# A change to a kernel

A Trainium2 kernel in Tile. Each change is traced through the code before it is run; then its result is given, and at the end why.

## The inputs

From the reference program:

~~~python
D_MODEL = 1024
BATCH = 1
SEQ = 256
DEPTH = 2
HEAD_DIM = 64
A_HEADS = 4
IDX_HEADS = 8
IDX_DIM = 64
DSA_TOPK_MAX = 256
DSA_IDX_SCALE = (IDX_HEADS ** -0.5) * (IDX_DIM ** -0.5)
B_HEADS = 4
MOBA_BLOCK = 256
MOBA_TOPK = 3
MOBA_Q_CHUNK = 64
C_HEADS = 8
Q_BLOCK = 128
D_FF = 2816
ROPE_THETA = 10000.0
RMS_EPS = 1e-6
A_WIDTH = A_HEADS * HEAD_DIM
B_WIDTH = B_HEADS * HEAD_DIM
C_WIDTH = C_HEADS * HEAD_DIM
MIX_WIDTH = A_WIDTH + B_WIDTH + C_WIDTH
IN_SIZES = (A_WIDTH, HEAD_DIM, HEAD_DIM, IDX_HEADS * IDX_DIM, IDX_DIM, IDX_HEADS,
            B_WIDTH, B_WIDTH, B_WIDTH,
            C_WIDTH, C_WIDTH, C_WIDTH, C_HEADS, C_WIDTH)
IN_WIDTH = sum(IN_SIZES)
kernel_name = "hybrid_dsa_moba_fox_macaron"
_drawn_inputs = setup_inputs
def setup_inputs(seed: int = 0) -> dict:
    key = jax.random.key(seed)
    ks = jax.random.split(key, 24)
    def w(k, shape, fan_in):
        return jax.random.normal(k, shape, jnp.float32) * (fan_in ** -0.5)
    def gain(k, shape):
        return 1.0 + 0.05 * jax.random.normal(k, shape, jnp.float32)
    return {
        "x": jax.random.normal(ks[0], (BATCH, SEQ, D_MODEL), jnp.float32),
        "ffn1_norm": gain(ks[1], (DEPTH, D_MODEL)),
        "ffn1_w_gate": w(ks[2], (DEPTH, D_MODEL, D_FF), D_MODEL),
        "ffn1_w_up": w(ks[3], (DEPTH, D_MODEL, D_FF), D_MODEL),
        "ffn1_w_down": w(ks[4], (DEPTH, D_FF, D_MODEL), D_FF),
        "mix_norm": gain(ks[5], (DEPTH, D_MODEL)),
        "w_in": w(ks[6], (DEPTH, D_MODEL, IN_WIDTH), D_MODEL),
        "forget_bias": jax.random.uniform(ks[7], (DEPTH, C_HEADS), jnp.float32, 1.0, 4.0),
        "a_q_norm": gain(ks[8], (DEPTH, HEAD_DIM)),
        "a_k_norm": gain(ks[9], (DEPTH, HEAD_DIM)),
        "b_q_norm": gain(ks[10], (DEPTH, HEAD_DIM)),
        "b_k_norm": gain(ks[11], (DEPTH, HEAD_DIM)),
        "c_q_norm": gain(ks[12], (DEPTH, HEAD_DIM)),
        "c_k_norm": gain(ks[13], (DEPTH, HEAD_DIM)),
        "w_out": w(ks[14], (DEPTH, MIX_WIDTH, D_MODEL), MIX_WIDTH),
        "ffn2_norm": gain(ks[15], (DEPTH, D_MODEL)),
        "ffn2_w_gate": w(ks[16], (DEPTH, D_MODEL, D_FF), D_MODEL),
        "ffn2_w_up": w(ks[17], (DEPTH, D_MODEL, D_FF), D_MODEL),
        "ffn2_w_down": w(ks[18], (DEPTH, D_FF, D_MODEL), D_FF),
    }
def setup_inputs(seed=0):
    import zlib
    import numpy as np
    out = dict(_drawn_inputs(seed))
    spreads = {}
    factors = {'a_q_norm': 6.051,
     'a_k_norm': 5.381,
     'b_q_norm': 6.539,
     'b_k_norm': 7.018,
     'c_q_norm': 6.051,
     'c_k_norm': 5.632}
    for name, (base, spread) in spreads.items():
        noise = np.random.default_rng([zlib.crc32(name.encode()), seed]).standard_normal(out[name].shape)
        drawn = base * np.exp(spread * noise) if base else spread * noise
        out[name] = __import__('jax').numpy.asarray(drawn.astype(out[name].dtype))
    for name, factor in factors.items():
        out[name] = (out[name] * factor).astype(out[name].dtype)
    return out
~~~

## The kernel

This version passes the check below. Parts that the changes do not touch are left out, as marked.

~~~python
import itertools
from contextlib import ExitStack
import numpy as np
import concourse.bass as bass
import concourse.tile as tile
from concourse import mybir
from concourse._compat import with_exitstack
F32 = mybir.dt.float32
F32R = mybir.dt.float32r
I32 = mybir.dt.int32
AF = mybir.ActivationFunctionType
ALU = mybir.AluOpType
AX = mybir.AxisListType
PSUM = bass.MemoryType.PSUM
P = 128
S = 256
D = 1024
KT = D // P
DFF = 2816
NF = DFF // P
DEPTH = 2
HD = 64
TOPK = 64
EPS = 1e-6
NEG = -1e30
IDX_SCALE = (8 ** -0.5) * (64 ** -0.5)
RSQRT_MAGIC = 1597463007.0 - (1 << 22) - (1 << 30)
RAW_BUFS = 5
SPLIT_BUFS = 8
HID_BUFS = 6
DOWN_LAG = 4
OUT_TAIL = 3
HALVES_AHEAD = 2
WARM = 6
# ... lines 35 to 47 stand in the diff
    ("iq", [(384, 512, 0)]),
    ("ib", [(896, 328, 0), (3272, 8, 328)]),
    ("b", [(1224, 512, 0)]),
    ("a", [(0, 384, 0)]),
    ("ck", [(2248, 512, 0)]),
    ("cq", [(1736, 512, 0)]),
    ("cv", [(2760, 512, 0)]),
    ("cg", [(3280, 512, 0)]),
]
OUT_ORDER = [2, 3, 0, 1, 4, 5, 6, 7]
class Weights:
    def __init__(self, tc, raw_pool, split_pool):
        self.nc = tc.nc
        self.raw_pool, self.split_pool = raw_pool, split_pool
        self.raws, self.units = [], []
        self.raw_tiles, self.split_tiles, self.srcs = {}, {}, {}
# ... lines 64 to 66 left out
    def add_raw(self, shape, parts):
        self.raws.append((shape, parts))
        self.left.append(0)
        return len(self.raws) - 1
    def add_unit(self, raw, view, n, shape):
        self.units.append((raw, view, n, shape))
        self.left[raw] += 1
    def issue(self):
        while self.n_dma < len(self.raws) and self.n_dma < self.n_raw_done + RAW_BUFS:
            shape, parts = self.raws[self.n_dma]
            n = shape[0] * shape[1]
            t = self.raw_pool.tile([P, 2048], F32, name="raw", tag="raw")
            self.raw_tiles[self.n_dma] = t[:, :n].rearrange("p (a b) -> p a b", a=shape[0])
            if self.n_dma >= self.by_hand:
                for i in range(len(parts)):
                    self.load(self.n_dma, i)
            self.n_dma += 1
    def load(self, raw, i):
        at, src = self.raws[raw][1][i]
        self.nc.sync.dma_start(self.raw_tiles[raw][at], src)
    def pump(self, count=1, low=None):
        for _ in range(count):
# ... lines 89 to 94 left out
    def high_tiles(self):
        raw, view, n, shape = self.units[self.n_split]
        src = view(self.raw_tiles[raw])
        h = self.split_pool.tile([P, 1024], F32R, name="wh", tag="wh")
        l = self.split_pool.tile([P, 1024], F32R, name="wl", tag="wl")
        hv = h[:, :n].rearrange("p (a b) -> p a b", a=shape)
        lv = l[:, :n].rearrange("p (a b) -> p a b", a=shape)
        self.split_tiles[self.n_split] = (hv, lv)
        self.srcs[self.n_split] = src
        self.n_split += 1
        return src, hv, lv
    def high(self):
        src, hv, _ = self.high_tiles()
        self.nc.scalar.copy(hv, src)
    def low(self, engine=None):
        hv, lv = self.split_tiles[self.n_low]
        (engine or self.nc.vector).tensor_tensor(lv, self.srcs[self.n_low], hv.bitcast(F32), op=ALU.subtract)
        self.low_done()
    def low_done(self):
        del self.srcs[self.n_low]
# ... lines 115 to 120 left out
    def take(self):
        while self.n_low <= self.n_used:
            self.low()
        r = self.split_tiles.pop(self.n_used)
        self.n_used += 1
        return r
@with_exitstack
def kernel_body(ctx: ExitStack, tc: tile.TileContext, x, ffn1_norm, ffn1_w_gate, ffn1_w_up, ffn1_w_down,
                      mix_norm, w_in, forget_bias, a_q_norm, a_k_norm, b_q_norm, b_k_norm, c_q_norm, c_k_norm,
                      w_out, ffn2_norm, ffn2_w_gate, ffn2_w_up, ffn2_w_down, const, out):
    nc = tc.nc
    cp = ctx.enter_context(tc.tile_pool(name="cp", bufs=1))
    raw_pool = ctx.enter_context(tc.tile_pool(name="raw", bufs=RAW_BUFS))
    split_pool = ctx.enter_context(tc.tile_pool(name="split", bufs=SPLIT_BUFS))
    xp = ctx.enter_context(tc.tile_pool(name="xp", bufs=1))
    hp = ctx.enter_context(tc.tile_pool(name="hp", bufs=HID_BUFS))
    tp = ctx.enter_context(tc.tile_pool(name="tp", bufs=9))
# ... lines 138 to 148 stand in the diff
    cst = cp.tile([P, 644], F32, name="cst")
    ident = cp.tile([P, P], F32, name="ident")
    rows, more_rows = tmp(P)[:16], tmp(P)[:32]
    gT = cp.tile([P, 48], F32, name="gT")
    def load_gains(to, g, eng):
        eng.dma_start(to, g.rearrange("l (k p) -> (l k) p", p=P))
    def turn_gains():
        ps = bank("gu")
        T.transpose(ps[:, :16], rows, ident[:16, :16])
        V.tensor_copy(gT[:, 0:16], ps[:, :16])
    ones = cp.tile([P, P], F32, name="ones")
    G.memset(ones, 1.0)
    minus_half = cp.tile([P, 32], F32, name="minus_half")
    G.memset(minus_half, -0.5)
    G.affine_select(out=ident, in_=ones, pattern=[[-1, P]], compare_op=ALU.is_equal, fill=0.0, base=0,
                    channel_multiplier=1)
    def load_x(mp):
        cols = slice(256 * mp, 256 * mp + 256)
        nc.sync.dma_start(trunk[:, :, cols], x[0].rearrange("(t p) d -> p t d", p=P)[:, :, cols])
    load_x(0)
    load_gains(rows, ffn1_norm, nc.scalar)
    A.activation(tmp(P), ones, AF.Exp)
    def head_gains(l):
        gb = at.tile([P, 6, HD], F32, name="gb", tag="sg")
        for i, g in enumerate((a_q_norm, a_k_norm, b_q_norm, b_k_norm, c_q_norm, c_k_norm)):
            nc.sync.dma_start(gb[:, i], bass.AP(tensor=g.tensor, offset=g.offset + l * HD, ap=[[0, P], [1, HD]]))
        return gb
    W = Weights(tc, raw_pool, split_pool)
    def add_ffn(wg, wu, wd, first=False):
        gsrc, usrc, dsrc = (w.rearrange("(k p) c -> p k c", p=P) for w in (wg, wu, wd))
        rid = {}
        def half(kind, i):
            j = i // 2
            if (kind, j) not in rid:
                if kind == "d":
                    rid[kind, j] = W.add_raw((2, D), [(np.s_[:], dsrc[:, 2 * j:2 * j + 2, :])])
                else:
                    src = gsrc if kind == "g" else usrc
                    src = src[:, :, 256 * j:256 * j + 256]
# ... lines 188 to 211 left out
        for _, cols in CHUNKS:
# ... lines 213 to 235 left out
    for mp in range(2, 4):
        load_x(mp)
    for i in range(2):
        W.load(i, 2)
    load_gains(more_rows[0:16], mix_norm, nc.sync)
    load_gains(more_rows[16:32], ffn2_norm, nc.sync)
# ... lines 242 to 255 left out
    cqa = [at.tile([P, 8, HD], F32, name=f"cqa{t}", tag=f"cqa{t}") for t in range(2)]
    cka = [at.tile([P, 8, HD], F32, name=f"cka{t}", tag=f"cka{t}") for t in range(2)]
    va = [at.tile([P, 8, HD], F32, name=f"va{t}", tag=f"va{t}") for t in range(2)]
    head_of = cp.tile([P, 4, P], F32R, name="head_of")
    lf = at.tile([P, 2, 4, 32], F32, name="lf", tag="lf")
    vA = [at.tile([P, HD], F32, name=f"vA{t}", tag=f"vA{t}") for t in range(2)]
    vB = [at.tile([P, 4, HD], F32, name=f"vB{t}", tag=f"vB{t}") for t in range(2)]
    G.memset(lf, 0.0)
    def mm(o, l, r, start, stop):
        T.matmul(o, l, r, start=start, stop=stop, skip_group_check=True)
    def mm3(o, lhs, rhs, start, stop):
        mm(o, lhs[0], rhs[0], start, False)
        mm(o, lhs[0], rhs[1], False, False)
        mm(o, lhs[1], rhs[0], False, stop)
    def rsqrt(dst, src, per, n, tag):
        y = sm.tile([P, 32], F32, name="y_" + tag, tag="y_" + tag, bufs=1)[:, :n]
        V.tensor_scalar(dst, src, per, EPS, op0=ALU.mult, op1=ALU.add)
        G.tensor_tensor(y, dst, minus_half[:, :n], op=ALU.pow)
        return y
    class Norm:
        def __init__(self, which, l):
            self.col = 16 * which + 8 * l
# ... lines 278 to 301 stand in the diff
            A.activation(tmp(512), trunk[:, t, 512 * c:512 * c + 512], AF.Square,
                         accum_out=self.ss[:, 2 * c + t:2 * c + t + 1])
        def sums(self):
            a = sm.tile([P, 2], F32, name="msq", tag="msq")
# ... lines 306 to 320 stand in the diff
            start, stop)
    def residual(q, ps, factor, cols=slice(0, 512)):
        t, c = q % 2, q // 2
        d = trunk[:, t, 512 * c + cols.start:512 * c + cols.stop]
        V.scalar_tensor_tensor(d, ps, factor, d, op0=ALU.mult, op1=ALU.add)
        return d
    def ffn(norm, nxt, aside=None, first=False):
        hid = {}
        def down(k):
            w = W.take()
            for q in range(4):
                tokens(acc[q], q, hid[k], w, k == 0, False)
            del hid[k]
        def finish(ks):
            ws = [(k, W.take()) for k in ks]
            dst = out[0].rearrange("(t p) d -> p t d", p=P)
            for q in range(4):
                for c in ((0, 512),) if q < 3 else ((0, 256), (256, 512)):
                    c = slice(*c)
                    o = bank("gu")[:, :S] if c.start else acc[q][:, c]
                    if c.start:
                        residual(q, acc[q][:, c], 0.25, c)
                    for k, w in ws:
                        tokens(o, q, hid[k], w, c.start > 0 and k == ks[0], k == ks[-1], c)
                    d = residual(q, o, 0.25, c)
                    at = 512 * (q // 2) + c.start
                    nc.sync.dma_start(dst[:, q % 2, at:at + c.stop - c.start], d)
        class Pair:
            def __init__(self, ws=None):
                self.ws = ws or [[[v[:, k] for k in range(KT)] for v in W.take()] for _ in range(2)]
                self.ps = [bank("gu").rearrange("p (a b) -> p a b", a=2) for _ in range(2)]
            def wide(self, ks):
                for w, ps in zip(self.ws, self.ps):
                    for k in ks:
                        mm(ps, w[0][k], norm.x[:, k], k == 0, False)
            def narrow(self, ks):
                for w, ps in zip(self.ws, self.ps):
                    for k in ks:
                        mm(ps[:, 0], w[1][k], norm.h[:, k], False, k == KT - 1)
            def swapped(self, between):
                for w, ps in zip(self.ws, self.ps):
                    for k in range(KT):
                        mm(ps[:, 0], w[1][k], norm.h[:, k], k == 0, False)
# ... lines 364 to 368 left out
            def both(self, ks=range(KT)):
                self.wide(ks)
                self.narrow(ks)
                return self.ps
        def summed(ps):
            o = tmp(S)
            A.copy(o, ps[:, 1])
            V.tensor_tensor(o, ps[:, 0], o, op=ALU.add)
            return o
        def gated(t_):
            V.tensor_tensor(t_, t_, norm.rb, op=ALU.mult)
            th = tmp(S)
            A.activation(th, t_, AF.Tanh, scale=0.5)
            return t_, th
        def hidden(f, t_, th, u, pumps=1):
            late = f >= NF - 2
            V.tensor_tensor(t_, u, t_, op=ALU.mult)
            hh = hp.tile([P, S], F32R, name="hh", tag="hh")
            hl = hp.tile([P, S], F32R, name="hl", tag="hl")
            (V.tensor_copy if late else A.copy)(hh, t_)
            if not late:
                W.pump(pumps)
            V.tensor_tensor(hl, t_, hh.bitcast(F32), op=ALU.subtract)
            if late:
                W.pump(pumps)
            hid[f] = (hh, hl)
        def silu(t_, th):
            V.scalar_tensor_tensor(t_, th, 1.0, t_, op0=ALU.add, op1=ALU.mult)
            V.tensor_tensor(t_, t_, norm.rb, op=ALU.mult)
        def opening():
            low = [W.high_tiles() for _ in range(2)]
            p0, p1 = (Pair([[[v[:, k, f * P:(f + 1) * P] for k in range(4)] for v in (h, l)] for _, h, l in low])
                      for f in range(2))
            def split(i, m, high, E):
                src, h, l = low[i]
                ks = slice(2 * m, 2 * m + 2)
                high(h[:, ks], src[:, ks])
                E.tensor_tensor(l[:, ks], src[:, ks], h[:, ks].bitcast(F32), op=ALU.subtract)
            def wide(i, k):
                for p in (p0, p1):
                    mm(p.ps[i], p.ws[i][0][k], norm.x[:, k], k == 0, False)
# ... lines 410 to 452 stand in the diff
            src, h, _ = W.high_tiles()
            G.tensor_copy(h, src)
            W.high()
            W.low()
            W.low()
            squares(1)
            high = [W.take() for _ in range(2)]
            for f, p in enumerate((p0, p1)):
                for w, u in zip(p.ws, high):
                    for part, v in zip(w, u):
                        part.extend(v[:, k, f * P:(f + 1) * P] for k in range(4))
            return p0, p1
        lo, hi = range(KT // 2), range(KT // 2, KT)
        if first:
            p0, p1 = opening()
        else:
            p0, p1 = Pair(), Pair()
            p0.wide(lo)
            norm.half(1)
            p0.narrow(lo)
            p1.both(lo)
        W.pump()
        norm.sums()
        (g0, u0), (g1, u1) = p0.both(hi), p1.ps
        W.pump()
        g0, u0 = summed(g0), summed(u0)
        W.pump()
        p1.wide(hi)
        norm.broadcast(first)
        p1.narrow(hi)
        W.pump()
        t_, th = gated(g0)
# ... lines 485 to 488 left out
        acc = [bank("acc") for _ in range(4)]
# ... lines 490 to 531 left out
        ks = list(range(NF - DOWN_LAG, NF))
        return tail(acc, hid, ks, 0.25, nxt) if nxt else finish(ks)
    def tail(acc, rhs, ks, factor, make_norm, late=None):
# ... lines 535 to 559 left out
    def mixer_tables(l):
        gb = head_gains(l)
        for i in range(4):
# ... lines 563 to 567 left out
            G.tensor_tensor(tab[:, i, 0], cs[:, :, 0:64], gs, op=ALU.mult)
            G.tensor_tensor(tab[:, i, 1, :, 0:32], cs[:, :, 64:96], gs[:, :, 32:64], op=ALU.mult)
            G.tensor_tensor(tab[:, i, 1, :, 32:64], cs[:, :, 96:128], gs[:, :, 0:32], op=ALU.mult)
        G.tensor_tensor(gc, gb[:, 4], gb[:, 5], op=ALU.mult)
        G.tensor_scalar(gc, gc, HD ** -0.5, None, op0=ALU.mult)
    def mixer(l, norm, nxt):
        side, count = [], itertools.count()
        step = [0]
        def at_step(n, fn):
            side.append((n, next(count), fn))
# ... lines 578 to 584 left out
        def rope(x, ta, tb, E=G):
            n = x.shape[1]
            bc = lambda a: a[:, None, :].to_broadcast([P, n, a.shape[1]])
            b = tp.tile([P, S], F32, name="swapped", tag="swapped", bufs=2)
            b = heads(b[:, :n * HD], n)
            G.tensor_tensor(b[:, :, 0:32], x[:, :, 32:64], bc(tb[:, 0:32]), op=ALU.mult)
            G.tensor_tensor(b[:, :, 32:64], x[:, :, 0:32], bc(tb[:, 32:64]), op=ALU.mult)
            E.tensor_tensor(x, x, bc(ta), op=ALU.mult)
            E.tensor_tensor(x, x, b, op=ALU.add)
        def scale_heads(dst, x, rs):
            n = dst.shape[1]
            wide = x.to_broadcast([P, n, HD]) if x.shape[1] < n else x
            G.tensor_tensor(dst, wide, rs[:, :, None].to_broadcast([P, n, HD]), op=ALU.mult)
        def squares(ps, t, n):
            sq = tmp(64 * n)
            A.activation(sq, ps, AF.Square, scale=norm.r[:, t:t + 1])
            return heads(sq, n)
        def square_sums(ss, sq):
            V.tensor_reduce(ss, sq, axis=AX.X, op=ALU.add)
        def head_rs(ss, n, tag):
            return rsqrt(ss, ss, 1.0 / HD, n, tag)
        def minus(rs, n, tag):
            m = sm.tile([P, 32], F32, name="minus_" + tag, tag="minus_" + tag, bufs=1)[:, :n]
            G.tensor_scalar(m, rs, -1.0, None, op0=ALU.mult)
            return m
# ... lines 610 to 624 stand in the diff
                mm(b[:, cols], q[rows_], k[rows_], start, True)
        st = {}
        def post_iq(ps):
            rot = [[hp.tile([P, S], F32, name="iqr", tag="hl") for _ in range(2)] for t in range(2)]
            for t in range(2):
                for jj in range(2):
                    evac(rot[t][jj], ps[t][:, jj * S:(jj + 1) * S], t)
                    rope(heads(rot[t][jj], 4), cs[:, t, 0:64], cs[:, t, 64:128], V)
            def turn_iq(jj):
                if jj == 0:
                    st["iqT"] = at.tile([P, 4, S], F32, name="iqT", tag="kT")
                pairs_T(st["iqT"][:, 2 * jj:2 * jj + 2], [rot[t][jj] for t in range(2)])
            for jj in range(2):
                at_step(8 + jj, lambda jj=jj: turn_iq(jj))
        def post_ib(ps):
            ss = sm.tile([P, 2, 4], F32, name="ssbq", tag="ss")
            st["iw"] = at.tile([P, 2, 8], F32, name="iw", tag="iw")
# ... lines 642 to 644 left out
            rot = [hp.tile([P, S], F32, name="bqr", tag="hl") for _ in range(2)]
            ikd = [at.tile([P, 2, HD], F32, name=f"ikd{t}", tag=f"kd{t}") for t in range(2)]
# ... lines 647 to 649 left out
            for t in range(2):
                x = small[t][:, None, 0:64]
                rope(x, cs[:, t, 0:64], cs[:, t, 64:128], V)
                V.tensor_copy(ikd[t], x.to_broadcast([P, 2, HD]))
                V.tensor_tensor(fg[:, t], small[t][:, 72:80], fb[:, l], op=ALU.add)
                V.tensor_scalar(st["iw"][:, t], small[t][:, 64:72], IDX_SCALE, None, op0=ALU.mult)
            sq = []
            for t in range(2):
                evac(rot[t], ps[t][:, 72:328], t)
                sq.append(squares(ps[t][:, 72:328], t, 4))
                rope(heads(rot[t], 4), tab[:, 2, 0, t], tab[:, 2, 1, t])
            def bq_norm():
                for t in range(2):
                    square_sums(ss[:, t], sq[t])
                st["rb"] = minus(head_rs(ss.rearrange("p t h -> p (t h)"), 8, "bq"), 8, "b")
            at_step(9, bq_norm)
            def bq_turn():
                st["bqT"] = at.tile([P, 2, S], F32, name="bqT", tag="qs")
                pairs_T(st["bqT"], rot)
            at_step(B_TURN, bq_turn)
            def log_sigmoid():
                A.activation(la, fg, AF.Abs)
                A.activation(la, la, AF.Exp, scale=-1.0)
                A.activation(la, la, AF.Ln, bias=1.0)
                A.activation(small[0][:, 0:1], ones[:, 0:1], AF.Exp)
            at_step(SUMS_STEP - 3, log_sigmoid)
            def forget():
                for t in range(2):
                    V.scalar_tensor_tensor(lf[:, t, :, 0:8], fg[:, t, None, :].to_broadcast([P, 4, 8]), 0.0,
                                           la[:, t, None, :].to_broadcast([P, 4, 8]), op0=ALU.min, op1=ALU.subtract)
            at_step(SUMS_STEP - 2, forget)
            st["ikT"] = at.tile([P, 1, S], F32, name="ikT", tag="ikT")
            at_step(10, lambda: pairs_T(st["ikT"], [d.rearrange("p a b -> p (a b)") for d in ikd]))
# ... lines 683 to 689 stand in the diff
                             st["ikT"][:, 0, :n], i == 0)
                sc = st["score"][t]
                for g, pair in enumerate(bs):
                    rl = [tmp(512) for _ in pair]
                    for r, b in zip(rl, pair):
                        A.activation(r, b, AF.Relu)
                    for i in range(per):
                        for e in range(2):
                            h = 2 * (g * per + i) + e
                            V.scalar_tensor_tensor(sc, rl[e][:, i * n:(i + 1) * n], st["iw"][:, t, h:h + 1],
                                                   st["cmask"][t] if h == 0 else sc, op0=ALU.mult, op1=ALU.add)
            def index_begin():
                st["score"] = [at.tile([P, P * (t + 1)], F32, name=f"score{t}", tag=f"score{t}") for t in range(2)]
                st["cmask"] = [causal[:, 0:P], causal[:, P:]]
# ... lines 704 to 706 left out
            def topk():
                m8 = [sm.tile([P, 8], F32, name="m8", tag="m8") for t in range(2)]
                for t in range(2):
                    V.max(out=m8[t], in_=st["score"][t])
                for t in range(2):
                    V.match_replace(out=st["score"][t], in_to_replace=m8[t], in_values=st["score"][t],
                                    imm_value=-3e38)
            def amask():
                am = at.tile([P, 3 * P], F32, name="amask", tag="amask")
                V.tensor_scalar(am[:, P:2 * P], st["score"][1][:, 0:P], -2e38, None, op0=ALU.is_gt)
                for t in range(2):
                    V.scalar_tensor_tensor(am[:, 2 * t * P:(2 * t + 1) * P], st["score"][t][:, t * P:(t + 1) * P],
                                           -2e38, future, op0=ALU.is_gt, op1=ALU.max)
                V.tensor_scalar(am, am, NEG, None, op0=ALU.mult)
                st["amask"] = am
# ... lines 722 to 724 left out
            def cumsum():
                b = bank("acc")[:, :S]
                mm(b, lf[:, 0].rearrange("p a b -> p (a b)"), tri, True, False)
                mm(b[:, P:], lf[:, 1].rearrange("p a b -> p (a b)"), tri[:, :P], False, True)
                fs = st["fs"] = at.tile([P, S], F32R, name="fs", tag="fs")
                A.activation(fs, b, AF.Copy, scale=-1.0)
# ... lines 731 to 735 left out
        def post_a(ps):
# ... lines 737 to 759 left out
            def a_turn():
                st["aqT"] = at.tile([P, 2, S], F32, name="aqT", tag="qs")
                st["akT"] = at.tile([P, 1, S], F32, name="akT", tag="ikT")
# ... lines 763 to 765 left out
        def post_b(ps):
# ... lines 767 to 781 left out
            def bk_turn():
                st["bkT"] = at.tile([P, 2, S], F32, name="bkT", tag="kT")
# ... lines 784 to 786 left out
            def qk_b(kind, h):
                return st["bqT"][:, h // 2], st["bkT"][:, h // 2]
            run_heads([("B", h) for h in range(4)], qk_b, "acc", lambda i, fn: at_step(B_STEP + i, fn))
        c_ss = at.tile([P, 2, 2, 8], F32, name="c_ss", tag="c_ss")
        def c_sums(i, dst, ps, when):
            sq = []
            for t in range(2):
                evac(dst[t], heads(ps[t], 8), t)
                sq.append(squares(ps[t], t, 8))
# ... lines 796 to 799 left out
        def post_ck(ps):
            c_sums(0, cka, ps, 21)
        def post_cq(ps):
            c_sums(1, cqa, ps, 25)
            for t in range(2):
                q = cqa[t]
                G.tensor_tensor(q, q, gc[:, None, :].to_broadcast([P, 8, HD]), op=ALU.mult)
            def c_norm():
                rs = head_rs(c_ss.rearrange("p i t h -> p (i t h)"), 32, "c")
                for t in range(2):
                    for i, d in enumerate((cka, cqa)):
# ... lines 811 to 815 left out
                evac(va[t], heads(ps[t], 8), t)
        def post_cg(ps):
            hr = sm.tile([P, 2], F32, name="hr", tag="hr")
            V.tensor_scalar(hr, norm.r, 0.5, None, op0=ALU.mult)
            sg = at.tile([P, 2, 512], F32, name="sg", tag="sg")
            for t in range(2):
                A.activation(sg[:, t], ps[t], AF.Tanh, scale=hr[:, t:t + 1])
            st["sg"] = sg
        def run_heads(hs, qk, tag, emit=None):
            pj, pt, op, sums, bs = {}, {}, {}, {}, {}
            blocks = ((slice(0, P), slice(0, P), slice(0, P)), (slice(P, 3 * P), slice(P, S), slice(0, S)))
            def scores(i):
                kind, h = hs[i]
# ... lines 829 to 835 stand in the diff
                for cols, qs, ks in blocks:
                    products(pair, cols, q[:, qs], k[:, ks], kind != "C" and cols.start == 0)
            def masks(i):
                kind, h = hs[i]
                b = bs.pop(i)
                mask = st["amask"] if kind == "A" else causal
                s = tmp(3 * P)
                nm = sm.tile([P, 2], F32, name="nm", tag="nm")
                for t, c in enumerate((slice(0, P), slice(P, 3 * P))):
                    scale = -1.0
                    if kind != "C":
                        col = (5 * t if kind == "A" else 4 * t) + h
                        scale = st["r" + kind.lower()][:, col:col + 1]
                    V.tensor_tensor_reduce(s[:, c], b[:, c], mask[:, c], scale, 3e38, op0=ALU.add, op1=ALU.min,
                                           accum_out=nm[:, t:t + 1])
                pj[i] = (s, nm)
            def exps(i):
                s, nm = pj[i]
                p = pp.tile([P, 3 * P], F32, name="p", tag="p", bufs=P_BUFS)
                sums[i] = sm.tile([P, 2], F32, name="sums", tag="ri", bufs=P_BUFS)
                for t, c in enumerate((slice(0, P), slice(P, 3 * P))):
                    A.activation(p[:, c], s[:, c], AF.Exp, bias=nm[:, t:t + 1], scale=-1.0,
                                 accum_out=sums[i][:, t:t + 1])
                pj[i] = p
            def divide(i):
                p, r = pj[i], sums.pop(i)
                half = (0.5, ALU.mult) if hs[i][0] == "C" else (None,)
                V.reciprocal(r, r)
# ... lines 864 to 895 stand in the diff
                    hl = hp.tile([P, S], F32R, name="ol", tag="hl")
# ... lines 897 to 905 stand in the diff
                              (exps, (0.25, 1.25, 2.8, 2.9)), (divide, (0.9, 1.4, 3.8, 3.9)),
                              (flip, (2.6, 2.7, 5.6, 5.7)), (values, (6.3, 6.3, 6.3, 6.3)), (outT, (6.8, 6.9))):
                for i, when in enumerate(whens):
                    emit(when, lambda fn=fn, i=i: fn(i))
        oT = {}
        posts = dict(iq=post_iq, ib=post_ib, a=post_a, b=post_b, ck=post_ck, cq=post_cq, cv=post_cv, cg=post_cg)
        for name, cols in CHUNKS:
            n = sum(c[1] for c in cols)
            ps = [bank("gu") for _ in range(2)]
            for u in range(4):
                w = W.take()
                for kk in range(2):
                    k = 2 * u + kk
                    for t in range(2):
                        ts = slice(t * P, (t + 1) * P)
                        mm3(ps[t][:, :n], (norm.h[:, k, ts], norm.l[:, k, ts]), [v[:, kk] for v in w],
                            k == 0, k == KT - 1)
                    if name == "iq" and k == 0:
                        norm.half(1)
                if name == "iq" and u == 1:
                    norm.sums()
                step[0] += 1
                run_side()
                W.pump(2 if name == "iq" else 1)
            posts[name](ps)
# ... lines 931 to 936 stand in the diff
            todo += [(j, hf) for j in range(HALVES_AHEAD, 8 - OUT_TAIL) for hf in range(2)]
            w = {}
            for j, hf in todo:
                if hf == 0:
                    w[j] = W.take()
                for q in (2 * hf, 2 * hf + 1):
                    tokens(acc[q], q, oT[OUT_ORDER[j]], w[j], j == 0, False)
                if hf == 1:
                    del w[j]
                    W.pump()
                yield
# ... lines 948 to 973 stand in the diff
                todo[word[0]](int(word[1:] or 0))
        do(AC_ORDER)
        for _ in halves:
            raise AssertionError
        return tail(acc, oT, OUT_ORDER[8 - OUT_TAIL:], 1.0, nxt, do)
    def before_mixer(l):
        if l == 0:
            V.memset(causal[:, P:2 * P], 0.0)
            for t in range(2):
                V.tensor_scalar(causal[:, 2 * t * P:(2 * t + 1) * P], future, NEG, None, op0=ALU.mult)
            A.copy(head_of, cst[:, 640:644, None].to_broadcast([P, 4, P]))
        mixer_tables(l)
    warm = bank("gu")
    def warm_up(n, begin=False):
        for i in range(n):
            mm(warm[:, :P], ones, ones, begin and i == 0, i == n - 1)
    warm_up(WARM, True)
    norm = Norm(0, 0)
    turn_gains()
    for l in range(DEPTH):
        norm = ffn(norm, lambda: Norm(1, l), lambda: before_mixer(l), l == 0)
        norm = mixer(l, norm, lambda: Norm(2, l))
        norm = ffn(norm, (lambda: Norm(0, l + 1)) if l + 1 < DEPTH else None)
# ... lines 997 to 999 left out
def _constants(np):
    inv = (1.0 / np.power(10000.0, np.arange(0, HD, 2, dtype=np.float64) / HD)).astype(np.float32)
    ang = np.arange(S, dtype=np.float32)[:, None] * inv[None, :]
# ... lines 1003 to 1008 left out
def kernel(**inputs):
# ... lines 1010 to 1014 left out
    for name in _INS + ["const"]:
        a = _constants(np) if name == "const" else np.ascontiguousarray(inputs[name])
        arrays[f"in_{name}_dram"] = a
        args.append(nc.dram_tensor(f"in_{name}_dram", a.shape, mybir.dt.from_np(a.dtype),
                                   kind="ExternalInput").ap())
    args.append(nc.dram_tensor("out_0_dram", (1, S, D), F32, kind="ExternalOutput").ap())
# ... lines 1021 to 1024 left out
~~~

## The check

Each version is built for the chip and then run in the instruction-level simulator with its race detector on. The run must end, and the outputs must be finite and agree with the reference within bounds. A version can fail by a data race, a semaphore race, a deadlock, NaN or inf, wrong values, a read of memory that it has not written, or a refusal by the build. The simulator fills memory that was never written with NaN and refuses most reads of bytes that still belong to an earlier tile. Tile gives a tile its slot at its first write; tiles of one tag take their slots in the order in which the code first writes them, while other ready work may be reordered; a deadlock over slots is found when the kernel is built.

## Change 1, to the kernel above

~~~diff
--- before.py
+++ after.py
@@ -35,13 +35,12 @@
 BRIDGE = 3
 P_BUFS = 6
 AC_ORDER = """
-    s0 s2 m0 e0 m1 c0 e1 m2 d0 m3 e2 d1 h h
-    s4 c1 e3 f0 f1 m4 m5 d2 g0 g1 d3 e4 h
-    v1 s6 e5 f2 f3 o0 m6 d4 m7 d5 h
-    v3 e6 o1 f4 f5 e7 s8 h h
-    m8 d6 m9 d7 v5 e8 o2 f6 f7 e9 s10 h h
-    m10 d8 m11 d9 v7 e10 o3 f8 f9 e11 h h
-    d10 d11 v9 o4 f10 f11
+    s0 s2 m0 e0 m1 c0 e1 m2 d0 m3 e2 d1 h h c1 e3 f0 f1 g d2 d3 h
+    s4 v1 m4 m5 e4 o0 h f2 f3 e5 d4 h
+    s6 v3 m6 d5 m7 e6 o1 h f4 f5 e7 d6 h
+    s8 v5 m8 d7 m9 e8 o2 h f6 f7 e9 d8 h
+    s10 v7 m10 d9 m11 e10 o3 f8 f9 e11 d10 h
+    v9 d11 o4 f10 f11
 """
 B_TURN, A_ROPE, B_STEP, A_ROOT, A_TURN, SUMS_STEP = 18, 18, 20, 22, 27, 25.2
 CHUNKS = [
@@ -138,11 +137,30 @@
     sm = ctx.enter_context(tc.tile_pool(name="sm", bufs=4))
     at = ctx.enter_context(tc.tile_pool(name="at", bufs=1))
     pp = ctx.enter_context(tc.tile_pool(name="pp", bufs=4))
-    psum = ctx.enter_context(tc.tile_pool(name="psum", bufs=4, space=PSUM))
+    psum = ctx.enter_context(tc.tile_pool(name="psum", bufs=1, space=PSUM))
     ctx.enter_context(tc.manual_schedule())
     V, A, G, T = nc.vector, nc.scalar, nc.gpsimd, nc.tensor
+    banks = {tag: psum.tile([P, 4, 512], F32, name="ps_" + tag) for tag in ("gu", "acc")}
+    in_turn = dict.fromkeys(banks, 0)
     def bank(tag):
-        return psum.tile([P, 512], F32, name="ps_" + tag, tag=tag)
+        i = in_turn[tag]
+        in_turn[tag] = (i + 1) % 4
+        return banks[tag][:, i]
+    def two(tag):
+        in_turn[tag] += in_turn[tag] % 2
+        i = in_turn[tag] % 4
+        in_turn[tag] = (i + 2) % 4
+        return banks[tag][:, i:i + 2]
+    def turn(ps, i, src):
+        for e in range(2):
+            r = slice(64 * e, 64 * e + 64)
+            T.transpose(ps[:, e, 64 * i:64 * i + 64], src[r], ident[r, r])
+    def turned(ps, i, n=1):
+        ps = ps[:, :, 64 * i:64 * (i + n)]
+        return ps if n == 1 else ps.rearrange("p e (b j) -> p b e j", j=64)
+    def split64(ap):
+        n = ap.shape[1] // P
+        return ap.rearrange("p (e j) -> p e j", e=2) if n == 1 else ap.rearrange("p (b e j) -> p b e j", b=n, e=2)
     def tmp(n):
         return tp.tile([P, 512], F32, name="tmp", tag="tmp")[:, :n]
     trunk = xp.tile([P, 2, D], F32, name="trunk")
@@ -278,24 +296,25 @@
             self.x = xp.tile([P, KT, 2, S], F32R, name="xhl", tag="xhl")
             self.h, self.l = self.x[:, :, 0], self.x[:, :, 1]
             self.ss = sm.tile([P, 4], F32, name="ss4", tag="ss4")
-        def high(self, m, src):
-            A.activation(self.h[:, m], src, AF.Copy, scale=gT[:, self.col + m:self.col + m + 1])
-        def low(self, m, src):
-            V.scalar_tensor_tensor(self.l[:, m], src, gT[:, self.col + m:self.col + m + 1],
-                                   self.h[:, m].bitcast(F32), op0=ALU.mult, op1=ALU.subtract)
-        def turn(self, mp):
-            ps = bank("acc").rearrange("p (m s) -> p m s", m=2)
-            for t in range(2):
-                for i in range(2):
-                    T.transpose(ps[:, i, t * P:(t + 1) * P], trunk[:, t, (2 * mp + i) * P:(2 * mp + i + 1) * P], ident)
+        def turn(self, ms):
+            ps = two("acc")
+            for i, m in enumerate(ms):
+                for t in range(2):
+                    turn(ps, 2 * i + t, trunk[:, t, m * P:(m + 1) * P])
             return ps
+        def parts(self, ms, ps):
+            for i, m in enumerate(ms):
+                A.activation(split64(self.h[:, m]), turned(ps, 2 * i, 2), AF.Copy,
+                             scale=gT[:, self.col + m:self.col + m + 1])
+            for i, m in enumerate(ms):
+                for t in range(2):
+                    ts = slice(t * P, (t + 1) * P)
+                    V.scalar_tensor_tensor(split64(self.l[:, m, ts]), turned(ps, 2 * i + t),
+                                           gT[:, self.col + m:self.col + m + 1], split64(self.h[:, m, ts].bitcast(F32)),
+                                           op0=ALU.mult, op1=ALU.subtract)
         def half(self, c):
-            ps = [self.turn(2 * c + i) for i in range(2)]
-            srcs = [(4 * c + i, ps[i // 2][:, i % 2]) for i in range(4)]
-            for m, src in srcs:
-                self.high(m, src)
-            for m, src in srcs:
-                self.low(m, src)
+            ms = range(4 * c, 4 * c + 4)
+            self.parts(ms, self.turn(ms))
             for t in range(2):
                 self.squares(t, c)
         def squares(self, t, c):
@@ -306,15 +325,15 @@
             V.tensor_tensor(a, self.ss[:, 0:2], self.ss[:, 2:4], op=ALU.add)
             self.r = rsqrt(a, a, 1.0 / D, 2, "n")
         def broadcast(self, more=False):
-            ps = bank("acc")
-            for t in range(2):
-                T.transpose(ps[:, t * P:(t + 1) * P], self.r[:, t:t + 1].to_broadcast([P, P]), ident)
+            ps = two("acc")
+            for t in range(2):
+                turn(ps, t, self.r[:, t:t + 1].to_broadcast([P, P]))
             if more:
-                T.transpose(ps[:, S:S + 32], more_rows, ident[:32, :32])
+                T.transpose(ps[:, 0, S:S + 32], more_rows, ident[:32, :32])
             self.rb = xp.tile([P, S], F32, name="rb", tag="rb")
-            A.copy(self.rb, ps[:, :S])
+            A.copy(split64(self.rb), turned(ps, 0, 2))
             if more:
-                A.copy(gT[:, 16:48], ps[:, S:S + 32])
+                A.copy(gT[:, 16:48], ps[:, 0, S:S + 32])
     def tokens(o, q, hid, w, start, stop, cols=slice(0, 512)):
         t, c = q % 2, q // 2
         mm3(o, [h[:, t * P:(t + 1) * P] for h in hid], [v[:, 0, 512 * c + cols.start:512 * c + cols.stop] for v in w],
@@ -410,43 +429,31 @@
             def narrow(i, k):
                 for p in (p0, p1):
                     mm(p.ps[i][:, 0], p.ws[i][1][k], norm.h[:, k], False, False)
-            def turn(mp):
-                ps = []
-                for m in (2 * mp, 2 * mp + 1):
-                    ps.append(bank("acc")[:, :S])
-                    for t in range(2):
-                        T.transpose(ps[-1][:, t * P:(t + 1) * P], trunk[:, t, m * P:(m + 1) * P], ident)
-                return ps
-            def parts(mp, ps):
-                for i in range(2):
-                    norm.high(2 * mp + i, ps[i])
-                for i in range(2):
-                    norm.low(2 * mp + i, ps[i])
             def squares(c):
                 for t in range(2):
                     norm.squares(t, c)
-            xT = turn(0)
+            xT = norm.turn((0, 1))
             warm_up(BRIDGE)
             for m in range(2):
                 ks = (2 * m, 2 * m + 1)
-                parts(m, xT)
+                norm.parts(ks, xT)
                 split(0, m, G.tensor_copy, V)
                 split(1, m, A.copy, G)
                 for k in ks:
                     wide(0, k)
                 if m:
-                    xT = turn(2)
+                    xT = norm.turn((4, 5))
                 for k in ks:
                     narrow(0, k)
                 if m:
                     squares(0)
-                    parts(2, xT)
-                xT = turn(2 * m + 1)
+                    norm.parts((4, 5), xT)
+                xT = norm.turn((4 * m + 2, 4 * m + 3))
                 for k in ks:
                     wide(1, k)
                 for k in ks:
                     narrow(1, k)
-            parts(3, xT)
+            norm.parts((6, 7), xT)
             for _ in range(2):
                 W.low_done()
                 W.take()
@@ -610,15 +617,12 @@
         def evac(dst, ps, t, scale=None):
             A.activation(dst, ps, AF.Copy, scale=norm.r[:, t:t + 1])
         def pairs_T(dst, xs):
+            ps = two("acc")
             n = dst.shape[1]
-            for j in range(0, n, 2):
-                m = min(2, n - j)
-                ps = bank("acc")
-                for i in range(m):
-                    for t in range(2):
-                        T.transpose(ps[:, i * S + t * P:i * S + (t + 1) * P],
-                                    xs[t][:, (j + i) * P:(j + i + 1) * P], ident)
-                A.copy(dst[:, j:j + m], ps[:, :m * S].rearrange("p (h s) -> p h s", h=m))
+            for i in range(n):
+                for t in range(2):
+                    turn(ps, 2 * i + t, xs[t][:, i * P:(i + 1) * P])
+            A.copy(split64(dst.rearrange("p h s -> p (h s)")), turned(ps, 0, 2 * n))
         def products(bs, cols, q, k, start):
             for e, b in enumerate(bs):
                 rows_ = slice(HD * e, HD * (e + 1))
@@ -683,7 +687,7 @@
             def index(t):
                 n = P * (t + 1)
                 per = 4 // (t + 1)
-                bs = [[bank("acc") for _ in range(2)] for _ in range(t + 1)]
+                bs = [[ps[:, e] for e in range(2)] for ps in [two("acc") for _ in range(t + 1)]]
                 for j in range(4):
                     i = j % per
                     products(bs[j // per], slice(i * n, (i + 1) * n), st["iqT"][:, j, t * P:(t + 1) * P],
@@ -829,7 +833,8 @@
                 if h % 2:
                     return
                 q, k = qk(kind, h)
-                pair = bs[i], bs[i + 1] = bank(tag), bank(tag)
+                both = op[i // 2] = two(tag)
+                pair = bs[i], bs[i + 1] = both[:, 0], both[:, 1]
                 if kind == "C":
                     for cols, _, ks in blocks:
                         products(pair, cols, head_of[:, h // 2], st["fs"][:, ks], cols.start == 0)
@@ -864,32 +869,35 @@
                 for t, c in enumerate((slice(0, P), slice(P, 3 * P))):
                     (V if emit else G).tensor_scalar(p[:, c], p[:, c], r[:, t:t + 1], half[0], ALU.mult, *half[1:])
             def flip(i):
-                b = bank(tag)
-                for j in range(3):
-                    T.transpose(b[:, j * P:(j + 1) * P], pj[i][:, j * P:(j + 1) * P], ident)
-                d = pp.tile([P, 3 * P], F32, name="pT", tag="pT")
-                (A.copy if emit or i % 2 else V.tensor_copy)(d, b[:, :3 * P])
-                pt[i] = d
-                del pj[i]
+                if i % 2 == 0:
+                    return
+                ps = op[i // 2]
+                for e in range(2):
+                    p = pj.pop(i - 1 + e)
+                    for j in range(3):
+                        turn(ps, 3 * e + j, p[:, j * P:(j + 1) * P])
+                for e in range(2):
+                    d = pt[i - 1 + e] = pp.tile([P, 3 * P], F32, name="pT", tag="pT")
+                    (A.copy if emit or e else V.tensor_copy)(split64(d), turned(ps, 3 * e, 3))
             def values(i):
                 kind, h = hs[i]
                 if h % 2 == 0:
                     return
-                b = op[i // 2] = bank(tag)[:, :S]
+                b = op[i // 2][:, :, 3 * P:]
                 ds = [pt.pop(i - 1), pt.pop(i)]
-                for t in range(2):
-                    qs = slice(t * P, S)
+                for t, q in ((0, 0), (0, 1), (1, 1)):
                     for j, d in enumerate(ds):
                         v = vA[t] if kind == "A" else (vB if kind == "B" else va)[t][:, h - 1 + j]
-                        mm(b[HD * j:HD * (j + 1), qs], v, d[:, 2 * t * P:2 * P + t * P], t == 0, t == 1)
+                        mm(b[HD * j:HD * (j + 1), q], v, d[:, (t + q) * P:(t + q + 1) * P], t == 0, t == q)
             def outT(i):
                 kind, h = hs[2 * i]
                 k = dict(A=0, B=2, C=4)[kind] + h // 2
-                b = op.pop(i)
+                b = op.pop(i)[:, :, 3 * P:]
                 E = V
+                flat = lambda x: x.rearrange("p (t c) -> p t c", t=2)
                 if kind == "C":
-                    o = tmp(S)
-                    V.scalar_tensor_tensor(o, st["gate"][:, h // 2], 1.0, b, op0=ALU.add, op1=ALU.mult)
+                    o = flat(tmp(S))
+                    V.scalar_tensor_tensor(o, flat(st["gate"][:, h // 2]), 1.0, b, op0=ALU.add, op1=ALU.mult)
                     b, E = o, G
                 if k < 6:
                     hh = hp.tile([P, S], F32R, name="oh", tag="hh")
@@ -897,9 +905,9 @@
                 else:
                     both = tp.tile([P, 512], F32R, name="ohl", tag="tmp")
                     hh, hl = both[:, :S], both[:, S:]
-                A.copy(hh, b)
+                A.copy(flat(hh), b)
                 oT[k] = (hh, hl)
-                E.tensor_tensor(hl, b, hh.bitcast(F32), op=ALU.subtract)
+                E.tensor_tensor(flat(hl), b, flat(hh).bitcast(F32), op=ALU.subtract)
             if emit is None:
                 return scores, masks, exps, divide, flip, values, outT
             for fn, whens in ((scores, (-0.5, -0.5, -0.5, -0.5)), (masks, (-0.4, 0.5, 1.5, 2.5)),
@@ -931,6 +939,7 @@
         while side:
             step[0] += 1
             run_side()
+        in_turn["acc"] = 0
         acc = [bank("acc") for _ in range(4)]
         def out_halves():
             todo = [(j, 0) for j in range(HALVES_AHEAD)] + [(j, 1) for j in range(HALVES_AHEAD)]
@@ -948,26 +957,28 @@
         halves = out_halves()
         late_sb = xp.tile([P, 3, 4, S], F32, name="cT", tag="xhl")
         st["gate"] = late_sb[:, 2]
-        def turned(b, dst, src, E):
-            for i in range(2):
-                for t in range(2):
-                    T.transpose(b[:, i * S + t * P:i * S + (t + 1) * P], src(t, i), ident)
-            (E.copy if E is A else E.tensor_copy)(dst, b.rearrange("p (a b) -> p a b", a=2))
+        spare = banks["acc"][:, 2:4]
         def c_T(g):
-            for i, src, E in ((0, cqa, A), (1, cka, V)):
-                flat = [x.rearrange("p h d -> p (h d)") for x in src]
-                turned(acc[2 + i], late_sb[:, i, 2 * g:2 * g + 2],
-                       lambda t, j: flat[t][:, (2 * g + j) * P:(2 * g + j + 1) * P], E)
-        def gate_T(g):
-            turned(acc[2 + g], late_sb[:, 2, 2 * g:2 * g + 2],
-                   lambda t, j: st["sg"][:, t, (2 * g + j) * P:(2 * g + j + 1) * P], A)
+            for i, src in enumerate((cqa, cka)):
+                for j in range(2):
+                    for t in range(2):
+                        flat = src[t].rearrange("p h d -> p (h d)")
+                        turn(spare, 4 * i + 2 * j + t, flat[:, (2 * g + j) * P:(2 * g + j + 1) * P])
+            for i, copy in enumerate((A.copy, V.tensor_copy)):
+                copy(split64(late_sb[:, i, 2 * g:2 * g + 2].rearrange("p h s -> p (h s)")), turned(spare, 4 * i, 4))
+        def gate_T():
+            for j in range(4):
+                for t in range(2):
+                    turn(spare, 2 * j + t, st["sg"][:, t, j * P:(j + 1) * P])
+            for j in (0, 2):
+                A.copy(split64(late_sb[:, 2, j:j + 2].rearrange("p h s -> p (h s)")), turned(spare, 2 * j, 4))
         def qk_ac(kind, h):
             if kind == "A":
                 return st["aqT"][:, h // 2], st["akT"][:, 0]
             return late_sb[:, 0, h // 2], late_sb[:, 1, h // 2]
         hs = [("A", h) for h in range(4)] + [("C", h) for h in range(8)]
         scores, masks, exps, divide, flip, values, outT = run_heads(hs, qk_ac, "gu")
-        todo = dict(s=scores, m=masks, e=exps, d=divide, f=flip, v=values, o=outT, c=c_T, g=gate_T,
+        todo = dict(s=scores, m=masks, e=exps, d=divide, f=flip, v=values, o=outT, c=c_T, g=lambda _: gate_T(),
                     h=lambda _: next(halves))
         def do(text):
             for word in text.split():
~~~

### Trace

1. The hunks, in order.
- `AC_ORDER` is rewritten: the placement of `s`, `v`, `f`, `g`, `c1` and `h` words changes.
- The PSUM pool goes to `bufs=1` with two tiles [P,4,512] F32. New names: `banks`, `in_turn`, `two`, `turn`, `turned`, `split64`. `bank` becomes a view.
- `Norm.turn/parts/half/broadcast` use pairs of `acc` banks. `opening` drops its local `turn` and `parts`.
- `pairs_T` and `index` take pairs from `two("acc")`.
- `scores` stores its pair in `op`. `flip` and `values` reuse that pair. `outT` reads [P,2,128].
- `in_turn["acc"] = 0` precedes the four `acc` banks. `spare` is acc banks 2 and 3. `c_T` and `gate_T` are rewritten, and `g` takes no index.

2. Space. A bank is 2 KiB per partition, 512 fp32. Each tile is 4*512*4 = 8192 bytes, four banks, and two tiles make 16 KiB, all eight banks. Before, two tags with four one-bank slots also made eight. The total is the same. Both `psum.tile` calls carry a name and no `tag`. Whether that separates their tags inside a comprehension turns on the builder, so nothing rests on it.

3. `turn`. For e = 0 and 1 the input is `src[r]`, [64,128] at partition 0 or 64, with `ident[r, r]` [64,64] on the same partitions. The output is [128,64] in bank e. Can two row tiles meet in one bank? The Trainium skill's PSUM page names different row tiles writing one bank as a collision. Here e=0 goes to bank 0 of the pair and e=1 to bank 1, so the two row tiles stay in separate banks. Element j of half e of block i lands at `[e, 64*i + j]`. `turned` with n>1 gives (b, e, j) and `split64` splits the destination as (b e j), so the order agrees. With n == 1 both sides are (e, j).

4. `Norm.turn(ms)` with four ms: i up to 3, block 2*3+1 = 7, columns 448:512. It fits exactly. `parts` reads blocks 2i and 2i+1 for m, the same as written. In `opening`, m=0 uses (0,1), then (2,3); m=1 uses (4,5), then (6,7), because `4 * m + 2` is 2 and 6. All eight ms are covered. `broadcast` writes blocks 0 and 1 (columns 0:128 of each bank), with `more_rows` at columns 256:288 of bank 0, and reads the same places.

5. `pairs_T`: n=2 gives blocks 0..3, `turned(ps, 0, 4)`; n=1 gives two blocks. The destination lengths are 512 and 256, which match.

6. `flip`, `values` and `outT`. Odd i writes blocks 3e+j, 0..5, columns 0:384 in both banks. The scores lay in 0:384 too, so `m` of both heads must precede `f`. `m0 m1` come before `f1` and `m2 m3` before `f3`; the later lines keep this. `values` writes 384:512. The (t,q) triples (0,0), (0,1), (1,1) read d blocks 0, 1 and 2, as the old slices did. Flags: (0,0) start and stop, (0,1) start, (1,1) stop. In bank q=1, j=0 covers quadrants 0-1 and j=1 quadrants 2-3, so one start does not clear the other's bits. No start lies between (0,1) and (1,1) on the same quadrants.

7. Does `s4` before `v1` hurt? `s0` takes gu pair 2, `s2` pair 0, `s4` pair 2 again. `s4` writes 0:384 after f1's copies have been written in the program. `v1` then writes 384:512 of the same banks through `op[0]`. Its start clears bits and not data, and s4's groups are complete by then. `m4` still reads intact scores. `o0` reads 384:512 before `v5` writes there. Closed by the order `s4 v1 ... o0 ... v5`.

8. The words `c0 c1 g` use acc banks 2 and 3. Which halves write those? The generator gives:
- `[(j, 0) for j in range(HALVES_AHEAD)]`: (0,0), (1,0).
- `[(j, 1) ...]`: (0,1), (1,1).
The first two write acc[0] and acc[1] only. In the new order two `h` precede `c1` and `g`, and the third `h`, which is (0,1), comes after `g`. acc[2] and acc[3] are therefore free when the transposes use them.

9. How many halves exist, against how many `h` words? With `HALVES_AHEAD = 2` and `OUT_TAIL = 3`, the first list has 4 entries. `todo += [(j, hf) for j in range(HALVES_AHEAD, 8 - OUT_TAIL) for hf in range(2)]` runs j = 2, 3, 4 and adds 6. The generator yields 10 times.
Old order, `h` by line: 2, 1, 1, 2, 2, 2, 0. The sum is 10. That agrees with the guard `for _ in halves: raise AssertionError`, which passes only when the eleventh advance ends the generator.
New order by line:
- line 1: `d1 h h` and the closing `d3 h`: 3.
- line 2: `o0 h` and `d4 h`: 2, total 5.
- line 3: `o1 h` and `d6 h`: 2, total 7.
- line 4: `o2 h` and `d8 h`: 2, total 9.
- line 5: `o3 h` and `d10 h`: 2, total 11.
- line 6: none.
The sum is 11, one more than the generator holds.

10. Checking this by walking the halves: h1 (0,0), h2 (1,0), h3 (0,1), h4 (1,1), h5 (2,0), h6 (2,1), h7 (3,0), h8 (3,1), h9 (4,0), h10 (4,1). The first `h` of line 5 is h10. The second, after `d10`, is h11. The first read of `oT[0]` is h5 after `o0`, of `oT[1]` h7 after `o1`, and of `oT[4]` h9 after `o2`, so each `oT` entry exists. Only the count is off.

11. What does h11 do? `h=lambda _: next(halves)` has no default. After (4,1) the generator body falls off its loop and `next` raises StopIteration. `do` calls `todo[word[0]](int(word[1:] or 0))` with nothing around it that catches. `do(AC_ORDER)` stands directly in `mixer`, a plain function called from `kernel_body`, so no enclosing iteration absorbs the exception. It leaves while the instructions of layer 0 are still being laid down, before the assertion loop and before any simulation.

12. The remaining words: each `e` follows its `m`, each `d` its `e`, and each odd `f` both of its `d`s (d2 d3 before f3, d5 before f5, d7 before f7, d9 before f9, d11 before f11). `int("" or 0)` for `g` passes 0 to the lambda. These close. The call for v11 and o5 in `tail` is left out and is not reached.

13. Weighing. The bank reuse and the row tiles hold on the printed lines. The surplus `h` is certain on every schedule, because it is Python control flow with fixed constants, and it comes before any scheduling or slot check. The forecast is that the kernel is not built: construction stops on an exhausted generator. Of the kinds of failure, the build refusing the kernel fits.

Verdict before the run: the build refuses it (chance of passing: 4 in 100).

### Result

The version passed the check. It also gave the right result on a Trainium2 chip.

## Why change 1 passed

A near version failed with a data race:

~~~text
PsumBankConflict: PSUM bank conflict (core 0): PE WRITE(ps_gu_87) and the earlier PE WRITE(ps_gu_87) both use PSUM bank 3, partitions 0-31, and nothing orders them: the earlier instruction is PE instruction #1642 and engine PE is only synchronized with PE instructions through #1625. PSUM collision: two Tensor Engine matmuls from different row tiles (stationary operands at SBUF partitions 0 and 64, tiling mode 64x128) write the same PSUM bank quadrant (partitions 0-127 and 0-127) without ordering. The PE array runs different row tiles of one tiling mode concurrently; on trn2 this is NRT error 1004 (PSUM_COLLISION) at 4 or more fp32 columns per matmul and silently wrong sums at 1-2 columns.
[cut]
~~~

From that version to this one (the hunks that bear on the fault; 2 others are left out):

~~~diff
--- before.py
+++ after.py
@@ -36,11 +36,10 @@
 P_BUFS = 6
 AC_ORDER = """
-    s0 s2 m0 e0 m1 c0 e1 m2 d0 m3 e2 d1 h h
-    s4 c1 e3 f0 f1 m4 m5 d2 g d3 e4 h
-    v1 s6 e5 f2 f3 o0 m6 d4 m7 d5 h
-    v3 e6 o1 f4 f5 e7 s8 h h
-    m8 d6 m9 d7 v5 e8 o2 f6 f7 e9 s10 h h
-    m10 d8 m11 d9 v7 e10 o3 f8 f9 e11 h h
-    d10 d11 v9 o4 f10 f11
+    s0 s2 m0 e0 m1 c0 e1 m2 d0 m3 e2 d1 h h c1 e3 f0 f1 g d2 d3 h
+    s4 v1 m4 m5 e4 o0 h f2 f3 e5 d4 h
+    s6 v3 m6 d5 m7 e6 o1 h f4 f5 e7 d6 h
+    s8 v5 m8 d7 m9 e8 o2 h f6 f7 e9 d8 h
+    s10 v7 m10 d9 m11 e10 o3 f8 f9 e11 d10 h
+    v9 d11 o4 f10 f11
 """
 B_TURN, A_ROPE, B_STEP, A_ROOT, A_TURN, SUMS_STEP = 18, 18, 20, 22, 27, 25.2
@@ -835,5 +834,6 @@
                     return
                 q, k = qk(kind, h)
-                pair = bs[i], bs[i + 1] = bank(tag), bank(tag)
+                both = op[i // 2] = two(tag)
+                pair = bs[i], bs[i + 1] = both[:, 0], both[:, 1]
                 if kind == "C":
                     for cols, _, ks in blocks:
@@ -872,5 +872,5 @@
                 if i % 2 == 0:
                     return
-                ps = two(tag)
+                ps = op[i // 2]
                 for e in range(2):
                     p = pj.pop(i - 1 + e)
@@ -884,19 +884,19 @@
                 if h % 2 == 0:
                     return
-                b = op[i // 2] = bank(tag)[:, :S]
+                b = op[i // 2][:, :, 3 * P:]
                 ds = [pt.pop(i - 1), pt.pop(i)]
-                for t in range(2):
-                    qs = slice(t * P, S)
+                for t, q in ((0, 0), (0, 1), (1, 1)):
                     for j, d in enumerate(ds):
                         v = vA[t] if kind == "A" else (vB if kind == "B" else va)[t][:, h - 1 + j]
-                        mm(b[HD * j:HD * (j + 1), qs], v, d[:, 2 * t * P:2 * P + t * P], t == 0, t == 1)
+                        mm(b[HD * j:HD * (j + 1), q], v, d[:, (t + q) * P:(t + q + 1) * P], t == 0, t == q)
             def outT(i):
                 kind, h = hs[2 * i]
                 k = dict(A=0, B=2, C=4)[kind] + h // 2
-                b = op.pop(i)
+                b = op.pop(i)[:, :, 3 * P:]
                 E = V
+                flat = lambda x: x.rearrange("p (t c) -> p t c", t=2)
                 if kind == "C":
-                    o = tmp(S)
-                    V.scalar_tensor_tensor(o, st["gate"][:, h // 2], 1.0, b, op0=ALU.add, op1=ALU.mult)
+                    o = flat(tmp(S))
+                    V.scalar_tensor_tensor(o, flat(st["gate"][:, h // 2]), 1.0, b, op0=ALU.add, op1=ALU.mult)
                     b, E = o, G
                 if k < 6:
~~~

The easiest place to break is a bank of `gu` written by both halves of the array. `products` and `turn` contract over 64 rows, at partitions 0 or 64. The deciding rule, from the message and the Trainium skill's PSUM page, is that different row tiles of one tiling mode may not write one bank × quadrant unordered.

`both = op[i // 2] = two(tag)` takes an aligned pair, and `ps = op[i // 2]` reuses it. The low half therefore always writes the even bank and the high half the odd one, in scores and transposes alike.

In the near version `b = op[i // 2] = bank(tag)[:, :S]` took a single bank and shifted the parity. If `gu` stands at 2 before `s0` (likely; some draws are not printed), `v1` takes 2, `s6` takes 3 and 0, and `ps = two(tag)` in `f3` takes 2 and 3. Bank 3 then gets `s6`'s partition-0 products and `f3`'s partition-64 transposes, with `m6` only later. The message gives bank 3 and partitions 0 and 64; it does not name the words.

The order matters too. Every new `s` follows the `f` of its pair's previous owner, whereas the old `s6` preceded `f2 f3`. `values` uses columns 384:512, which `outT` reads before that pair's next `values`.

The trace in hindsight. Step 9 is false at line 5 and in its new sum. It quotes line 5 as `o3 h` and `d10 h`, but the printed line is `o3 f8 f9 e11 d10 h`, with one `h`. It carried the pattern of lines 2 to 4 over without rereading. The counts are 3, 2, 2, 2, 1, 0: ten, equal to the generator's ten yields. Steps 10, 11 and 13 inherit the eleventh `h`; no StopIteration arises. Step 12 inherits it too where it says that the call for v11 and o5 in `tail` is not reached: `mixer` goes on to `tail`. Step 10's other placements hold: the fifth, seventh and ninth `h` follow `o0`, `o1` and `o2`.

Step 3 covered row tiles only inside `turn`. No step asked whether `products` and successive owners keep the same half on the same bank, or traced `index`, whose `two("acc")` gives that separation. Step 7 followed the columns but not this parity. The printed `in_turn[tag] += in_turn[tag] % 2` closes it.

To carry over. When 64-row matmuls or transposes share rotating PSUM banks, follow the bank parity of each row half across all owners, including any single-bank draw between pairs. When a word schedule drives a generator, count its words from the printed text line by line.
